# A change to a kernel

A Trainium2 kernel in raw Bass. Each change is traced through the code before it is run; then its result is given, and at the end why.

## The inputs

From the reference program:

~~~python
D_MODEL = 1024
BATCH = 1
SEQ = 256
DEPTH = 1
HEAD_DIM = 64
N_HEADS_FOX = 8
N_HEADS_MOBA = 8
FOX_WIDTH = N_HEADS_FOX * HEAD_DIM
MOBA_WIDTH = N_HEADS_MOBA * HEAD_DIM
MIX_WIDTH = FOX_WIDTH + MOBA_WIDTH
IN_WIDTH = 3 * FOX_WIDTH + 3 * MOBA_WIDTH + N_HEADS_FOX
Q_BLOCK = 128
MOBA_BLOCK = 256
MOBA_TOPK = 3
MOBA_Q_CHUNK = 64
NUM_BUCKETS = 32
MAX_DISTANCE = 128
N_EXPERTS = 32
TOP_K = 4
D_EXPERT = D_MODEL
SWIGLU_LIMIT = 7.0
SWIGLU_ALPHA = 1.702
EXPERT_ROW_BLOCK = 128
RMS_EPS = 1e-6
D_FF = 2816
F_GROUPS = 4
F_GROUP_CH = 128
F_WIDTH = F_GROUPS * F_GROUP_CH
DA_HEADS = 4
DA_HEAD_DIM = 64
DA_V_DIM = 2 * DA_HEAD_DIM
QK_WIDTH = DA_HEADS * 2 * DA_HEAD_DIM
V_WIDTH = DA_HEADS * DA_V_DIM
GATE_WIDTH = 2 * D_MODEL
IN_WIDTH_2 = F_WIDTH + 2 * QK_WIDTH + V_WIDTH + GATE_WIDTH
REL_BUCKETS = 32
REL_MAX_DIST = 128
NORM_EPS = 1e-6
SUBLN_EPS = 1e-5
_drawn_inputs = setup_inputs
def setup_inputs(seed=0):
    out = dict(first_inputs(seed))
    for name, value in second_inputs(seed + 1).items():
        if name != "x":
            out[name + "_2"] = value
    return out
def setup_inputs(seed=0):
    import zlib
    import numpy as np
    out = dict(_drawn_inputs(seed))
    spreads = {}
    factors = {'g_post_ffn': 3.39,
     'b_router': 2.841,
     'b_gate_up': 8.0,
     'b_down': 8.0,
     'ffn1_norm_2': 6.884,
     'mix_norm_2': 4.402,
     'lambda_q2_2': 37.52,
     'lambda_k2_2': 200.0,
     'subln_g_2': 179.325,
     'ffn2_norm_2': 29.562,
     'final_norm_2': 22.516,
     'rel_bias_2': 7.101,
     'lambda_k1_2': 4.118}
    for name, (base, spread) in spreads.items():
        noise = np.random.default_rng([zlib.crc32(name.encode()), seed]).standard_normal(out[name].shape)
        drawn = base * np.exp(spread * noise) if base else spread * noise
        out[name] = jnp.asarray(drawn.astype(out[name].dtype))
    for name, factor in factors.items():
        out[name] = (out[name] * factor).astype(out[name].dtype)
    return out
~~~

## The kernel

This version passes the check below. Parts that the changes do not touch are left out, as marked.

~~~python
import math
from contextlib import ExitStack
import concourse.bass as bass
import numpy as np
from concourse import mybir
F32 = mybir.dt.float32
F32R = mybir.dt.float32r
I32 = mybir.dt.int32
U32 = mybir.dt.uint32
ALU = mybir.AluOpType
ACT = mybir.ActivationFunctionType
AX = mybir.AxisListType.X
P = 128
T = 256
TT = T // P
D = 1024
KT = D // P
HALF = 512
DH = 64
NHEAD = 16
NE = 32
TOPK = 4
CH = 32
# ... lines 24 to 26 left out
QC = D // QUARTERS
GR = P
NGR = T // GR
DFF = 2816
FT = DFF // P
# ... lines 32 to 42 left out
R_C, R_GPM, R_GPF, R_F1, R_MN, R_F2, R_ADA, R_SUB, R_END = 0, 8, 16, 24, 32, 40, 48, 96, 97
# ... lines 44 to 64 left out
def two_blocks(nc, a, const1, const2, out):
    with ExitStack() as ctx:
        def sb(name, cols, parts=P, dt=F32):
            return ctx.enter_context(nc.sbuf_tensor(name, [parts, cols], dt))
        def last_address(cols):
            return nc.sbuf_base - 4 * cols
        def part(name, address, off, cols):
            return nc.alloc_sbuf_tensor_at(name, [P, cols], F32R, offset=address + 4 * off)
        sems = {}
        def sem(name):
            if name not in sems:
                sems[name] = ctx.enter_context(nc.semaphore(name))
            return sems[name]
        PS = ctx.enter_context(nc.psum_tensor("PS", [P, 8, HALF], F32))
        ring = sb("ring", SLOTS * SLAB)
        ring_at = last_address(SLOTS * SLAB)
        X = sb("X", TT * D)[:, :].rearrange("p (t d) -> p t d", t=TT)
# ... lines 82 to 93 stand in the diff
        VALS = sb("vals", 32 * 4)
        VC = sb("veccols", 104)
        AB = sb("adacols", 32)
        ST = sb("stats", 96)
        COND = sb("cond", 8)
# ... lines 99 to 101 left out
        def area(off, *shape, parts=P):
            n = int(np.prod(shape))
            assert off + n <= ARENA_COLS
            v = arena[0:parts, off:off + n]
            if len(shape) == 2:
                v = v.rearrange("p (a b) -> p a b", a=shape[0])
            elif len(shape) == 3:
                v = v.rearrange("p (a b c) -> p a b c", a=shape[0], b=shape[1])
            return v
        ident = K1[:, :]
        ones = ONES[:, :]
# ... lines 113 to 116 left out
        ADA_BANK = (6, 6, 7, 7, 7, 7)
# ... lines 118 to 125 left out
        MASK = area(12672, P)
        FLIP = area(12800, P)
        WF = area(15320, KT, CH)
        FPART = area(15576, T)
        BCOL = area(16384, 1)
        FOUR_ID = area(16352, CH)
        CUM_PARTS = [part(f"cum_{n}", arena_at, o, T)[:, :] for n, o in (("high", 12992), ("low", 12288))]
        ID_R, MASK_R = (part(n, arena_at, o, P)[:, :] for n, o in (("ident_r", 12544), ("mask_r", 12672)))
        TURNED = area(15576, QC)
        GB = [area(15840, 2, QC), XNf[:, 768:768 + 2 * QC].rearrange("p (a b) -> p a b", a=2)]
        OH = area(4096, T, parts=NE)
        RB1 = area(4352, 8, parts=NE)
        VROWS = area(4480, P, parts=R_END)
        BK = area(12752, TT, T)
        FEX = area(10240, 3, 16)
# ... lines 141 to 143 left out
        HID = [area(o, KT, CH) for o in (11264, 9408, 12288)]
# ... lines 145 to 148 left out
        BGU_PARTS = [part(f"bgu_{n}", arena_at, 7680 + HALF * j, HALF)[:, :] for j, n in enumerate(("high", "low"))]
        ROW_ID = area(8704, QUARTERS, NE + 1)
        XTE = [[HTf[:, QC * (INL * b + c):QC * (INL * b + c + 1)].rearrange("p (k j) -> p k j", k=KT)
                for c in range(INL)] for b in range(2)]
        SEL = area(9216, TT, CH * INL)
# ... lines 154 to 159 left out
        ESEL = [part(f"expert_rows_{j}", arena_at, 8960 + P * j, P)[:, :].rearrange("p (t i) -> p t i", t=QUARTERS)
# ... lines 161 to 173 left out
        POS_RAW, POS_HI, POS_LO = (HTf[:, 260 * j:260 * j + NP].bitcast(I32) for j in range(3))
        POS_HF, POS_LF = (HTf[:, 780 + 260 * j:780 + 260 * j + NP] for j in range(2))
        REL, BKX = area(13272, TT, T), area(14808, TT, T)
        RTMP = HTf[:, 0:TT * T].rearrange("p (a b) -> p a b", a=TT)
        GS = area(4096, KT, T)
        HH = part("hidden_high", arena_at, 6144, FT * T)[:, :].rearrange("p (k t) -> p k t", k=FT)
# ... lines 180 to 185 stand in the diff
        WHf = part("weights_high", ring_at, 0, 4 * D)
        WLf = part("weights_low", ring_at, 4 * D, 4 * D)
        FNR = area(0, D)
        SGB = area(4096, KT, 2, T)
        DIFF_BANKS = ((0, 1), (2, 3))
        ID_R2 = part("ident_r2", arena_at, 14336, P)[:, :]
        BIAS_PARTS = [part(f"bias_{n}", arena_at, o, 4 * TT * T)[:, :].rearrange("p (h t k) -> p h t k", h=4, t=TT)
                      for n, o in (("high", 14464), ("low", 0))]
# ... lines 194 to 206 left out
        MERGED = part("merged_parts", arena_at, 4096, 2 * KT * T)[:, :].rearrange("p (k a t) -> p k a t", k=KT, a=2)
# ... lines 208 to 210 left out
        WIN2, WFA, WOUT2, FF2 = FF1 + 9, FF1 + 13, FF1 + 15, FF1 + 16
        N_SLABS = FF2 + 9
        stream = [*range(MOE0), *range(FF1, WIN2 + 2), WOUT2, *range(WIN2 + 2, WOUT2), *range(FF2, N_SLABS)]
# ... lines 214 to 242 left out
        for part, g in enumerate(ADA):
# ... lines 244 to 247 left out
        for base, n in ((FF1, "ffn1"), (FF2, "ffn2")):
            for j in range(3):
                w = min(D, DFF - j * D)
                sources[base + 2 * j] = rows(a[n + "_wg_2"][0], 0, KT, j * D, w)
                sources[base + 2 * j + 1] = rows(a[n + "_wu_2"][0], 0, KT, j * D, w)
                sources[base + 6 + j] = rows(a[n + "_wd_2"][0], j * KT, w // P, 0, D)
        for j in range(4):
            sources[WIN2 + j] = rows(a["w_in_2"][0], 0, KT, j * D, D)
        sources[WFA] = rows(a["w_fourier_out_2"][0], 0, 4, 0, D)
# ... lines 257 to 263 stand in the diff
            return len(pieces) - 1
        def piece_views(p):
            slab, kind, k0, n0 = pieces[p]
            nk, n = (KT, P) if kind == "T" else (2, HALF)
            o = D * (p % 4)
            high, low = (w[:, o:o + D].rearrange("p (k n) -> p k n", k=nk)
                         for w in ((WHf1, WLf1) if slab < MOE0 else (WHf, WLf)))
            return slab_view(slab)[:, k0:k0 + nk, n0:n0 + n], high, low
        def unit(kind, slab, n0, eng, op, dst, tt=0, gate_tile=None, gate=0, guard=0):
            made[eng] += 1
            u = dict(i=len(units), kind=kind, slab=slab, n0=n0, eng=eng, op=op, dst=dst, tt=tt, gate_tile=gate_tile,
                     gate=gate, guard=guard, ordinal=made[eng], pieces=[])
            if kind == "T":
                u["pieces"] = [piece(slab, kind, 0, n0)]
            elif tt == 0:
                u["pieces"] = [piece(slab, kind, k, n0) for k in range(0, KT, 2)]
            else:
# ... lines 281 to 286 stand in the diff
        def q_units(slab, n0, dst, op):
            for j in range(4):
                unit("T", slab, n0 + j * P, "AD"[j % 2], op, dst[:, j, :])
        def v_units(slab, n0, dst):
            for tt in range(TT):
                unit("tok", slab, n0, "AD"[tt], "copy", dst[:, tt, :], tt=tt)
        m0 = mark()
        q_units(WIN[0], 0, QT[0], "scale")
        q_units(WIN[0], HALF, KTT[0], "copy")
        v_units(WIN[1], 0, V[0])
        q_units(WIN[1], HALF, QT[1], "scale")
        q_units(WIN[2], 0, KTT[1], "copy")
# ... lines 299 to 301 left out
        PIECES0 = len(pieces)
        wo1_pieces = [piece(WOUT, "tok", k, h * HALF) for k in range(0, KT, 2) for h in range(2)]
        wo1_done = len(pieces)
        down_pieces = []
        def ffn_units(base):
# ... lines 307 to 313 stand in the diff
                    used[t] = FT * len(down_pieces) + j * KT + t + 1
            down_pieces.append([[piece(base + 6 + j, "tok", k, h * HALF) for k in range(0, min(KT, FT - j * KT), 2)
                                 for h in range(2)] for j in range(3)])
        ffn_units(FF1)
        m2 = mark()
        v_units(WIN2, 0, U2)
        mu = mark()
        q_units(WIN2, HALF, QT2, "scale")
        q_units(WIN2 + 1, 0, KT2, "copy")
        v_units(WIN2 + 1, HALF, V2)
        mv = mark()
# ... lines 325 to 332 stand in the diff
        ffn_units(FF2)
        m4 = mark()
        down_done = [dp[2][-1] + 1 for dp in down_pieces]
# ... lines 336 to 338 left out
        for p, (slab, *_) in enumerate(pieces):
# ... lines 340 to 362 left out
        def chunks(eng, count, e, body, counted):
            body(done(e, 0), 0)
            def level(c):
                if c == INL:
                    return
                with eng.If(count > CH * c):
# ... lines 369 to 380 left out
        def last_piece(u):
            return next(n for n in (PIECES0, wo1_done, PIECESV, PIECES1, len(pieces)) if u["pieces"][-1] < n) - 1
# ... lines 383 to 398 left out
        def _(sp):
# ... lines 400 to 421 left out
            def load(g):
# ... lines 423 to 431 left out
                src = sources[g]
                dst = slab_view(g)[:, 0:src.shape[1], 0:src.shape[2]]
                if g == WIN[0]:
                    sp.dma_start(dst[:, :, 0:HALF], src[:, :, 0:HALF]).then_inc(sem("win_half"), 16)
                    dst, src = dst[:, :, HALF:D], src[:, :, HALF:D]
                sp.dma_start(dst, src).then_inc(slot_full[slot_of[g]], 16)
            def small(dst, src, s):
                sp.dma_start(dst, src).then_inc(sem(s), 16)
# ... lines 440 to 480 left out
        def _(pool):
            def load(dst, src, s):
                with nc.allow_non_contiguous_dma(reason="a few small vectors"):
                    pool.dma_start(dst, src).then_inc(sem(s), 16)
# ... lines 485 to 504 left out
            def gate_spread(n, dst):
                pool.wait_ge(sem("ada_row"), 3 if n == 0 else 6)
                for t in range(QUARTERS):
                    pool.dma_start(gate_dram[n:n + 1, t * QC:(t + 1) * QC], GB[n][CH * t:CH * t + 1, 0, :]).then_inc(sem("gg_out"), 16)
# ... lines 509 to 520 left out
            def link(ins):
                step[0] += 1
                ins.then_inc(sem("pool_step"), 1)
                pool.wait_ge(sem("pool_step"), step[0])
# ... lines 525 to 540 left out
        def _(act):
            def load(dst, src, s):
                act.dma_start(dst, src).then_inc(sem(s), 16)
            for r, n in ((R_C, "c"), (R_GPM, "g_pre_mix"), (R_GPF, "g_pre_ffn"), (R_F1, "ffn1_norm_2"), (R_MN, "mix_norm_2"),
                         (R_F2, "ffn2_norm_2"), (R_ADA, "b_ada"), (R_SUB, "subln_g_2")):
                rows_of = a[n].rearrange("o (k p) -> (o k) p", p=P)
                load(VROWS[r:r + rows_of.shape[0]], rows_of, "vec_in")
            load(K1[:, :], const1[:, C_ID:C_ID + P], "k_in")
            load(OH, const1[0:NE, C_OH:C_OH + T], "oh_in")
            load(RB1, a["rel_bias"], "oh_in")
            load(IOTA[:, :], const1[:, C_IOTA:C_IOTA + P], "tri_in")
            load(TRI, const1[:, C_TRI:C_TRI + 2 * T].rearrange("p (t n) -> p t n", t=TT), "tri_in")
            def f(out_, in_, func=ACT.Copy, **kw):
                return nc.scalar.activation(out_, in_, func, **kw)
            root_loads = [0]
            def load_root():
                o = 90 + root_loads[0]
                f(ST[0:1, o:o + 1], ones[0:1, 0:1], ACT.Sqrt)
                root_loads[0] += 1
            split = [0]
            def split_until(p):
                while split[0] <= p:
                    q = split[0]
                    if q == 0:
                        act.wait_ge(sem("win_half"), 16)
                    elif q == 4 or pieces[q][0] != pieces[q - 1][0]:
                        slab_wait(act, pieces[q][0])
                    if q >= 4:
                        act.wait_ge(sem("piece_mm"), q - 3)
# ... lines 570 to 592 stand in the diff
                if scale is not None:
                    norm_columns(k, scale, bias)
            def norm_rows(k, tt):
                if k:
# ... lines 597 to 602 left out
            def norm_columns(k, scale, bias):
                if k >= 2:
                    if k > 2:
                        split_until(split[0] + 1)
                    for kt in range(KT):
                        act.wait_ge(sem("norm_turned"), KT // 2 * k + kt // 2 + 1)
                        f(HTH[:, kt, :], PS[:, kt // 2, (kt % 2) * T:(kt % 2 + 1) * T],
                          scale=scale[:, kt:kt + 1]).then_inc(sem("ht_high"), 1)
                    return
                for n, kt in enumerate((2, 3, 6, 7)):
                    act.wait_ge(sem("norm_turned"), KT // 2 * k + kt // 2 + 1)
                    src = PS[:, kt // 2, (kt % 2) * T:(kt % 2 + 1) * T]
                    if n == 0 and bias is not None:
                        act.wait_ge(sem("ada_cols"), 2 * (k + 1))
                    if bias is None:
                        ins = f(HT[:, kt, :], src, scale=scale[:, kt:kt + 1])
                    else:
                        ins = f(HT[:, kt, :], src, ACT.Identity, scale=scale[:, kt:kt + 1], bias=bias[:, kt:kt + 1])
                    ins.then_inc(sem("ht_A"), 1)
                if k == 0:
                    for half in range(2):
# ... lines 624 to 626 left out
                        f(HTH1[:, ks, :], HT[:, ks, :]).then_inc(sem("ht1_high"), 1)
            def post_norm_and_norm(k, n, scale, bias):
                for tt in range(TT):
# ... lines 630 to 636 left out
                    act.wait_ge(sem("post_ms"), TT * k + tt + 1)
                    f(ST[:, 14 + tt:15 + tt], ST[:, 12 + tt:13 + tt], ACT.Sqrt).then_inc(sem("post_root"), 1)
                    if k:
                        split_until(split[0])
# ... lines 641 to 647 stand in the diff
            act.wait_ge(sem("wf_in"), 32)
# ... lines 649 to 657 stand in the diff
                f(MIXH[:, j, :], PS[:, MIX_BANK[j], 0:T]).then_inc(sem("mix_high"), 1)
            act.wait_ge(sem("buckets"), 1)
            split_at = {3: 0, 5: 2, 6: 3}
            for p in range(NHEAD // 2 + 1):
# ... lines 662 to 665 left out
                if p < NHEAD // 2:
# ... lines 667 to 671 left out
                    for qt in range(TT):
                        keys = slice(P * qt, P * (2 * qt + 1))
                        for n, bank in enumerate(SCORE_BANKS[b]):
                            c = slice(2 * qt + n, 2 * qt + n + 1)
                            ins = f(PR[b][:, n, keys], PS[:, bank, keys], ACT.Exp, bias=m[:, c], accum_out=total_of[:, c])
# ... lines 677 to 684 left out
                if p in split_at:
                    split_until(PIECES0 + split_at[p])
            split_until(PIECES0 + 5)
# ... lines 688 to 690 left out
            split_until(wo1_done - 1)
# ... lines 692 to 696 left out
            for tt in range(TT):
                f(RT[:, tt, 16:20], RT[:, tt, 0:4], ACT.Exp, bias=RT[:, tt, 24:25],
                  accum_out=RT[:, tt, 25:26])
                f(RT[:, tt, 32:64], LG[:, tt, :], ACT.Exp, bias=RT[:, tt, 24:25]).then_inc(sem("router_exp"), 1)
# ... lines 701 to 708 left out
            def gate(n, c):
                act.wait_ge(sem("gate_min"), n)
                act.wait_ge(sem("gated"), n - 1)
                f(SIG, GC, ACT.Sigmoid, scale=1.702).then_inc(sem("sig"), 1)
# ... lines 713 to 720 left out
            with act.Fori(0, NE // ACT_TURN) as i:
                for q in range(ACT_TURN):
                    e = i * ACT_TURN + q
                    n = load_count(act, e)
                    chunks(act, n, e, gate, [sem("sig")])
# ... lines 726 to 744 left out
            f(ST[0:1, 76:78], ST[0:1, 74:76], ACT.Exp).then_inc(sem("lam_exp"), 1)
# ... lines 746 to 749 left out
            for t in range(8 + 2):
# ... lines 751 to 756 left out
                if t < 8:
# ... lines 758 to 764 left out
                    for c in range(2):
                        ins = f(PD[b][:, c, :], PS[:, DIFF_BANKS[t % 2][c], 0:T], ACT.Exp,
# ... lines 767 to 778 left out
            f(OT[:, 2:4, :], PS[:, 7, :].rearrange("p (h t) -> p h t", h=2), scale=ST[:, 73:74]).then_inc(sem("sub_sb"), 1)
            copy_units(HALF_GATES, m3[0])
# ... lines 781 to 783 left out
            split_until(wo_done - 1)
            load_root()
            norm(4, VC[:, R_F2:R_F2 + 8], None)
            copy_units(m3[0], m4[0])
            split_until(len(pieces) - 1)
# ... lines 789 to 791 left out
        def _(pe):
            mm = nc.tensor.matmul
            def three(out_, lhs, rhs, first, last, **kw):
# ... lines 795 to 800 stand in the diff
                for k in range(2):
                    ins = three(PS[:, bank, :], [x[:, kt0 + k, t0] for x in parts], (high[:, k, :], low[:, k, :]),
                                first and k == 0, last and k == 1, skip_group_check=True)
                return ins
            def tok_piece(p, parts, kt0, bank_of, first, last):
                pe.wait_ge(sem("split_low"), p + 1)
                for tt in range(TT):
                    ins = tok_rows(p, tt, parts, kt0, bank_of(tt), first, last)
# ... lines 809 to 821 left out
            def unit_products(u0, u1, x, fresh=None):
                for u in units[u0:u1]:
                    new = fresh is not None and u["i"] - u0 < (1 if u["kind"] == "T" else 2)
                    if u["i"] >= 4:
                        prev = units[u["i"] - 4]
                        pe.wait_ge(sem("unit_" + prev["eng"]), prev["ordinal"])
                    if u["kind"] == "T":
                        p = u["pieces"][0]
                        pe.wait_ge(sem("split_low"), p + 1)
                        _, high, low = piece_views(p)
# ... lines 832 to 839 stand in the diff
                            if new:
                                pe.wait_ge(sem("ht_low"), KT * (fresh - 2) + max(2 * n + 2, 4))
                            tok_piece(p, x, 2 * n, lambda tt: (u["i"] - 1 + tt) % 4, n == 0, n == 3)
            def turn_norm(k):
                for tt in range(TT):
                    pe.wait_ge(sem("xn"), TT * k + tt + 1)
                    for kt in range(KT):
                        o = (kt % 2) * T + tt * P
                        ins = nc.tensor.transpose(PS[:, kt // 2, o:o + P], XN[:, tt, kt * P:(kt + 1) * P], ident)
# ... lines 849 to 856 left out
            def ada_rows(part):
# ... lines 858 to 860 left out
                bank = ADA_BANK[part]
# ... lines 862 to 864 left out
                for k in range(KT):
                    for t in range(QUARTERS):
                        dst = PS[CH * t:CH * (t + 1), bank, 0:QC]
                        ins = mm(dst if wide else dst.rearrange("p (j i) -> p j i", j=KT), COND[:, k:k + 1].to_broadcast([P, CH]),
                                 w[:, k, t * QC:(t + 1) * QC] if wide else mixed[:, k, :, t, :], start=k == 0, stop=k == KT - 1)
# ... lines 870 to 880 stand in the diff
            pe.wait_ge(sem("ht_A"), 4)
            pe.wait_ge(sem("ht_D"), 4)
            def few_columns(bank, w):
                for k in range(KT):
                    t = k % QUARTERS
                    ins = mm(PS[CH * t:CH * (t + 1), bank, 0:T], w[:, k, :], HT[:, k, :], start=k < QUARTERS, stop=k >= QUARTERS)
                return ins
            pe.wait_ge(sem("wf_in"), 32)
            few_columns(7, WF).then_inc(sem("f_part_mm"), 1)
# ... lines 890 to 896 stand in the diff
            unit_products(m0[0] + 4, FORGET_SUM, (HTH1, HTL))
            pe.wait_ge(sem("forget_log"), 1)
            pe.wait_ge(sem("tri_in"), 32)
            for tt in range(TT):
# ... lines 901 to 911 stand in the diff
                    pe.wait_ge(sem("att_exp"), p - 1)
                if p == 4:
                    pe.wait_ge(sem("toep_in"), 16)
                for qt in range(TT):
                    keys = P * (qt + 1)
                    into = [PS[:, b, P * qt:P * qt + keys] for b in banks]
                    for n in range(2):
                        o = slice(DH * n, DH * (n + 1))
                        mm(into[n], QT[kind][o, j, qt * P:(qt + 1) * P], KTT[kind][o, j, 0:keys], start=True, stop=False)
                    for n in range(2):
                        h = 2 * p + n
                        if kind == 0:
                            for half in CUM_PARTS:
                                mm(into[n], ID_R[:, h:h + 1].to_broadcast([P, P]), half[:, 0:keys], start=False, stop=False)
                            ins = mm(into[n][:, qt * P:keys], ID_R, MASK_R, start=False, stop=True)
                        else:
                            ins = mm(into[n], FLIP, TOEP[:, h - 8, T - keys:T], start=False, stop=True)
                ins.then_inc(sem("att_mm"), 1)
            def mix(p):
# ... lines 931 to 934 left out
                for seg, (kt, to, first, last) in enumerate(((0, slice(0, P), True, True), (0, slice(P, T), True, False),
                                                             (1, slice(P, T), False, True))):
                    for n in range(2):
                        ins = mm(PS[DH * n:DH * (n + 1), MIX_BANK[p], to], V[kind][:, kt, col + DH * n:col + DH * (n + 1)],
                                 PRT[:, n, seg * P:(seg + 1) * P], start=first, stop=last)
                ins.then_inc(sem("att_mixed"), 1)
            def turn_pair(p):
# ... lines 942 to 944 left out
                for n in range(2):
                    for c in range(3):
                        ins = nc.tensor.transpose(PS[:, 2 + n, c * P:(c + 1) * P], PR[p % 2][:, n, c * P:(c + 1) * P], ident)
# ... lines 948 to 999 left out
            mm(PS[0:1, 5, 2 * NE:3 * NE], ones[:, 0:1], MK[:, 1, :], start=False, stop=True).then_inc(sem("rank_mm"), 1)
# ... lines 1001 to 1018 left out
            def half_products(ready, places, half, b, c, esel, quarter):
                if half == 0:
                    for n, rows_ in enumerate(BGU_PARTS):
                        mm(PS[:, c % INL, :], esel.rearrange("p t i -> p (t i)"), rows_, start=n == 0, stop=False,
                           skip_group_check=True)
# ... lines 1024 to 1062 left out
            def down(of):
                ready, places = of
# ... lines 1065 to 1150 left out
            def down_products(b):
                for j, slab_pieces in enumerate(down_pieces[b]):
                    pe.wait_ge(sem("hid_low"), FT * b + min(FT, KT * (j + 1)))
# ... lines 1154 to 1165 left out
            pe.wait_ge(sem("unit_A"), mu[1])
            pe.wait_ge(sem("unit_D"), mu[2])
# ... lines 1168 to 1182 left out
            pe.wait_ge(sem("unit_A"), mv[1])
            pe.wait_ge(sem("unit_D"), mv[2])
            pe.wait_ge(sem("diff_ready"), 2)
            pe.wait_ge(sem("four_sb"), 4)
            mm(PS[:, 7, 0:1], ones[0:1, :], ST[0:1, 79:80], start=True, stop=True).then_inc(sem("lam_mm"), 1)
# ... lines 1188 to 1233 left out
            for j in range(KT):
                if j >= 4:
                    pe.wait_ge(sem("merged"), j - 3)
                for br, src in enumerate((YT, OT)):
                    w = slab_view(WFA + br)
                    for k in range(4):
                        ins = mm(PS[:, 4 + j % 4, br * T:(br + 1) * T], w[:, k, j * P:(j + 1) * P], src[:, k, :],
# ... lines 1241 to 1245 left out
            unit_products(m3[0], m4[0], (HTH, HTL), fresh=4)
            down_products(1)
        @block.vector
        def _(dve):
            v = nc.vector
            step = [0]
            def link(ins):
                step[0] += 1
                ins.then_inc(sem("dve_step"), 1)
                dve.wait_ge(sem("dve_step"), step[0])
            def stt(out_, in0, scalar, in1, op0, op1):
                return v.scalar_tensor_tensor(out=out_, in0=in0, scalar=scalar, in1=in1, op0=op0, op1=op1)
            split = [0]
            def split_until(p):
                while split[0] <= p:
                    q = split[0]
                    dve.wait_ge(sem("split_high"), q + 1)
                    if q >= 4:
                        dve.wait_ge(sem("piece_mm"), q - 3)
                    w, high, low = piece_views(q)
                    v.tensor_tensor(low, w, high, ALU.subtract).then_inc(sem("split_low"), 1)
                    split[0] += 1
            def hidden_low(tile, n):
                dve.wait_ge(sem("hid_high"), n + 1)
                v.tensor_tensor(HL[:, n % FT, :], tile, HH[:, n % FT, :], ALU.subtract).then_inc(sem("hid_low"), 1)
# ... lines 1271 to 1290 stand in the diff
                    dve.wait_ge(*u["ready"])
                    if u["op"] == "scale":
                        ins = v.tensor_scalar(u["dst"], src, DH ** -0.5, None, ALU.mult)
                    else:
                        ins = v.tensor_copy(u["dst"], src)
                    ins.then_inc(sem("unit_D"), 1)
                if waiting:
                    hidden_low(*waiting)
            def row_scale(k, tt):
                n = TT * k + tt + 1
                dve.wait_ge(sem("norm_ssq"), n)
                v.tensor_scalar(ST[:, 2 + tt:3 + tt], ST[:, tt:tt + 1], 1.0 / D, 1e-6, ALU.mult, ALU.add).then_inc(sem("norm_ms"), 1)
# ... lines 1303 to 1307 left out
            def norm(k, scale, bias, add=None):
                for tt in range(TT):
                    if add is not None:
                        add(tt)
# ... lines 1312 to 1315 left out
                norm_columns(k, scale, bias)
            def norm_columns(k, scale, bias):
                if k < 2:
                    dve.wait_ge(sem("ada_cols"), 2 * (k + 1))
                if k >= 2:
                    split_until(split[0] + 1)
                    for kt in range(KT):
                        dve.wait_ge(sem("ht_high"), KT * (k - 2) + (kt | 1) + 1)
                        stt(HTL[:, kt, :], PS[:, kt // 2, (kt % 2) * T:(kt % 2 + 1) * T], scale[:, kt:kt + 1],
                            HTH[:, kt, :], ALU.mult, ALU.subtract).then_inc(sem("ht_low"), 1)
                    return
                for kt in (0, 1, 4, 5):
                    dve.wait_ge(sem("norm_turned"), KT // 2 * k + kt // 2 + 1)
                    src = PS[:, kt // 2, (kt % 2) * T:(kt % 2 + 1) * T]
# ... lines 1330 to 1334 left out
                if k == 0:
                    for half in range(2):
                        dve.wait_ge(sem("ht1_high"), half + 1)
                        ks = slice(half * KT // 2, (half + 1) * KT // 2)
                        v.tensor_tensor(HTL[:, ks, :], HT[:, ks, :], HTH1[:, ks, :], ALU.subtract).then_inc(sem("ht1_low"), 1)
            def post_norm_rows(k, gg, tt):
# ... lines 1341 to 1353 left out
                v.tensor_scalar(m, m, 1.0 / D, 1e-6, ALU.mult, ALU.add).then_inc(sem("post_ms"), 1)
# ... lines 1355 to 1357 left out
                stt(X[:, tt, :], XN[:, tt, :], r, X[:, tt, :], ALU.mult, ALU.add).then_inc(sem("x_ver"), 1)
            def add_result(weight, n, whole, count):
                def add(tt):
# ... lines 1361 to 1369 left out
            def expert_row(tile, e):
                v.tensor_copy(tile, ROW_ID[:, :, bass.ds(e, 1)].to_broadcast([P, QUARTERS, CH])).then_inc(sem("esel"), 1)
            def distances():
# ... lines 1373 to 1377 left out
                for tt in range(TT):
                    ins = v.tensor_scalar(REL[:, tt, :], POS_HF[:, 0:T], POS_HF[:, T + tt:T + tt + 1], 65536.0,
                                          ALU.subtract, ALU.mult)
                link(ins)
                for tt in range(TT):
                    ins = stt(REL[:, tt, :], POS_LF[:, 0:T], POS_LF[:, T + tt:T + tt + 1], REL[:, tt, :], ALU.subtract, ALU.add)
                link(ins)
                link(v.tensor_scalar(BKX, REL, 0.0, 16.0, ALU.is_gt, ALU.mult))
                link(v.tensor_scalar(RTMP, BKX, 0.125, -1.0, ALU.mult, ALU.add))
                link(v.tensor_tensor(REL, REL, RTMP, ALU.mult))
            def buckets(n0, n1):
                for step_at in TWO_SIDED[n0:n1]:
                    link(stt(BKX, REL, float(step_at), BKX, ALU.is_ge, ALU.add))
            def ada_row(part, n):
# ... lines 1392 to 1394 left out
                link(v.tensor_tensor(b, PS[:, ADA_BANK[part], 0:QC], b, ALU.add))
                v.tensor_tensor(b, b, g, ALU.mult).then_inc(sem("ada_row"), 1)
            def ada_cols(part):
# ... lines 1398 to 1403 left out
                bias = VC[:, R_ADA + 8 * part:R_ADA + 8 * part + 8]
                dst = AB[:, 8 * (n - 1):8 * n]
                ins = v.tensor_tensor(dst, TURNED.rearrange("p (j r) -> p j r", r=CH)[:, :, 0], bias, ALU.add)
                if part in (1, 4):
                    link(ins)
# ... lines 1409 to 1430 stand in the diff
                copy_units(m0[0] + 2 * n, m0[0] + 2 * n + 2)
                buckets(6 + 3 * n, 9 + 3 * n)
            dve.sem_inc(sem("buckets"), 1)
# ... lines 1434 to 1453 stand in the diff
                v.tensor_tensor(HTH[:, j, :], PS[:, MIX_BANK[j], 0:T], MIXH[:, j, :], ALU.subtract).then_inc(sem("mix_low"), 1)
            parts_at = {1: (ada_row, 2, 0), 3: (ada_cols, 3), 5: (ada_cols, 4), 8: (ada_row, 5, 1)}
            split_at = {3: 0, 5: 2, 6: 3}
            for p in range(NHEAD // 2 + 1):
# ... lines 1458 to 1481 left out
                if p in split_at:
                    split_until(PIECES0 + split_at[p])
            v.memset(ROW_ID[:, :, NE:NE + 1], 0.0)
            link(v.tensor_copy(ROW_ID[:, :, 0:NE], ident.rearrange("p (t e) -> p t e", t=QUARTERS)))
            expert_row(ESEL[0], 0)
            split_until(PIECES0 + 5)
            mix_low(NHEAD // 2 - 1)
            dve.wait_ge(sem("bgu_high"), 1)
            v.tensor_tensor(BGU_PARTS[1], BGU_RAW, BGU_PARTS[0], ALU.subtract).then_inc(sem("bgu_low"), 1)
# ... lines 1491 to 1522 left out
            v.tensor_reduce(MK, EQ.rearrange("p t k e -> p t e k"), AX, ALU.add).then_inc(sem("chosen"), 1)
# ... lines 1524 to 1558 left out
            def gates(e, b):
# ... lines 1560 to 1566 left out
            def products(n, c):
# ... lines 1568 to 1579 left out
                stt(ga, UC, 1.0, ga, ALU.add, ALU.mult).then_inc(sem("product"), 1)
# ... lines 1581 to 1584 left out
            with dve.Fori(0, NE // DVE_TURN) as i:
                for q in range(DVE_TURN):
# ... lines 1587 to 1589 left out
                    chunks(dve, n, e, gates(e, q % 2), [sem("sel_gates")])
# ... lines 1591 to 1624 left out
            for h in range(4):
                copy_units(m1[0] + 10 + h if h else m1[0], m1[0] + 11 + h)
                high, low = BIAS_PARTS
# ... lines 1628 to 1630 left out
            v.tensor_copy(ID_R2, ident).then_inc(sem("diff_ready"), 1)
# ... lines 1632 to 1642 left out
            v.tensor_scalar(ST[0:1, 79:80], ST[0:1, 78:79], -1.0, -LAMBDA_INIT, ALU.mult, ALU.add).then_inc(sem("diff_ready"), 1)
# ... lines 1644 to 1650 left out
            split_until(PIECESV + 2)
            for t in range(8 + 1):
# ... lines 1653 to 1659 left out
                if t >= 1:
# ... lines 1661 to 1665 left out
                    stt(pr[:, 0, :], pr[:, 0, :], r[:, 0:1], pr[:, 1, :], ALU.mult, ALU.add).then_inc(sem("diff_norm"), 1)
            dve.wait_ge(sem("sub_sums"), 8)
            v.tensor_scalar(ST[:, 48:56], ST[:, 40:48], 1.0 / P, 1e-5, ALU.mult, ALU.add).then_inc(sem("sub_scales"), 1)
# ... lines 1669 to 1673 left out
                                          ST[:, 64 + 4 * qt + h:65 + 4 * qt + h], None, ALU.mult)
                ins.then_inc(sem("sub_scales"), 1)
            copy_units(mv[0], HALF_GATES)
            dve.wait_ge(sem("sub_turned"), 1)
# ... lines 1678 to 1684 stand in the diff
            for j in range(KT):
                dve.wait_ge(sem("branches_mm"), j + 1)
                if j:
                    dve.wait_ge(sem("merged"), j)
                link(v.tensor_tensor(MG, PS[:, 4 + j % 4, :], SGB[:, j, :, :].rearrange("p a b -> p (a b)"), ALU.mult))
                v.tensor_tensor(MSUM[j % 2], MG[:, 0:T], MG[:, T:2 * T], ALU.add).then_inc(sem("merged"), 1)
# ... lines 1691 to 1693 left out
            split_until(wo_done - 1)
            norm(4, VC[:, R_F2:R_F2 + 8], None, add_result(1.0, 3, "piece_mm", wo_done))
            copy_units(m3[0], m4[0])
            split_until(len(pieces) - 1)
            add = add_result(0.5, 4, "piece_mm", down_done[1])
            for tt in range(TT):
                add(tt)
# ... lines 1701 to 1703 left out
                stt(XN[:, tt, :], X[:, tt, :], ST[:, 6 + tt:7 + tt], FNR, ALU.mult, ALU.mult).then_inc(sem("result_ready"), 1)
# ... lines 1705 to 1721 left out
~~~

## The check

Each version is built for the chip and then run in the instruction-level simulator with its race detector on. The run must end, and the outputs must be finite and agree with the reference within bounds. A version can fail by a data race, a semaphore race, a deadlock, NaN or inf, wrong values, a read of memory that it has not written, or a refusal by the build. The simulator fills memory that was never written with NaN and refuses most reads of bytes that still belong to an earlier tile. The race detector takes semaphore waits and drains, with what follows from them, as order. Queue order serves between TensorE's matmuls and transposes, except in the row-tile case below; on another engine it does not order a compute instruction's write after an earlier compute instruction's read, whatever the distance. It also counts as data races, when nothing orders them, two engines on one PSUM bank and 32-partition quadrant, reads included; two matmuls from different row tiles of one tiling mode into one bank and quadrant; and two Pool instructions in which different Q7 cores both read or both write the same 16 partitions, the cores being counted from each operand's start partition. A wait on an engine's compute instruction covers its earlier compute instructions. Most reads of SBUF or PSUM bytes last written under another tensor's name are refused, padding included.

## Change 1, to the kernel above

~~~diff
--- before.py
+++ after.py
@@ -82,12 +82,12 @@
         XNf = sb("XN", TT * D)
         xn_at = last_address(TT * D)
         XN = XNf[:, :].rearrange("p (t d) -> p t d", t=TT)
-        HTf = sb("HT", KT * T)
-        ht_at = last_address(KT * T)
-        HT = HTf[:, :].rearrange("p (k t) -> p k t", k=KT)
         ARENA_COLS = 16512
-        arena = sb("arena", ARENA_COLS)
-        arena_at = last_address(ARENA_COLS)
+        rows_and_arena = sb("arena", KT * T + ARENA_COLS)
+        ht_at = last_address(KT * T + ARENA_COLS)
+        arena_at = ht_at + 4 * KT * T
+        HTf, arena = rows_and_arena[:, 0:KT * T], rows_and_arena[:, KT * T:KT * T + ARENA_COLS]
+        HT = HTf.rearrange("p (k t) -> p k t", k=KT)
         K1 = sb("ident", P)
         IOTA = sb("iota", P)
         ONES = sb("ones", P)
@@ -180,6 +180,7 @@
         HL = part("hidden_low", ring_at, SLAB, FT * T)[:, :].rearrange("p (k t) -> p k t", k=FT)
         HTH = part("ht_high", ht_at, 0, KT * T)[:, :].rearrange("p (k t) -> p k t", k=KT)
         HTL = part("ht_low", arena_at, 2048, KT * T)[:, :].rearrange("p (k t) -> p k t", k=KT)
+        HT_PAIR = part("ht_pair", ht_at, 0, 3 * KT * T)[:, :].rearrange("p (a k t) -> p a k t", a=3, k=KT)[:, 0::2]
         HTH1 = part("ht_high_1", xn_at, 0, KT * T)[:, :].rearrange("p (k t) -> p k t", k=KT)
         WHf1 = part("weights_high_1", ring_at, 3 * SLAB, 4 * D)
         WLf1 = part("weights_low_1", ring_at, 3 * SLAB + 4 * D, 4 * D)
@@ -257,7 +258,10 @@
         sources[WFA + 1] = rows(a["w_attn_out_2"][0], 0, 4, 0, D)
         sources[WOUT2] = rows(a["w_out_2"][0], 0, KT, 0, D)
         units = []
-        made = {"A": 0, "D": 0}
+        made = {"A": 0, "D": 0, "curve": 0, "second": 0}
+        SUMMED = ("silu", "sigmoid", "mul")
+        def second_of(u):
+            return area((8192 if u["op"] == "sigmoid" else 11776) + T * (u["i"] % 4), T)
         pieces = []
         def piece(slab, kind, k0, n0):
             pieces.append((slab, kind, k0, n0))
@@ -281,6 +285,12 @@
                 u["pieces"] = units[-1]["pieces"]
             u["ready"] = (sem("piece_mm"), u["pieces"][-1] + 1)
             units.append(u)
+            if op in SUMMED:
+                made["second"] += 1
+                u["second"] = made["second"]
+            if op in ("silu", "sigmoid"):
+                made["curve"] += 1
+                return made["curve"]
             return made[eng]
         def mark():
             return len(units), made["A"], made["D"]
@@ -307,7 +317,7 @@
             used = [0] * KT
             for j in range(3):
                 n = min(KT, FT - j * KT)
-                gates = [unit("T", base + 2 * j, t * P, "A", "silu", GS[:, t, :], guard=used[t]) for t in range(n)]
+                gates = [unit("T", base + 2 * j, t * P, "D", "silu", GS[:, t, :], guard=used[t]) for t in range(n)]
                 for t in range(n):
                     unit("T", base + 2 * j + 1, t * P, "D", "mul", FT * len(down_pieces) + j * KT + t,
                          gate_tile=GS[:, t, :], gate=gates[t])
@@ -325,8 +335,9 @@
         PIECESV = len(pieces)
         for j in range(2):
             for t in range(KT):
-                unit("T", WIN2 + 2 + j, t * P, "A", "sigmoid", SGB[:, t, j, :])
+                unit("T", WIN2 + 2 + j, t * P, "D", "sigmoid", SGB[:, t, j, :])
         m3 = mark()
+        curves_done = made["curve"]
         HALF_GATES = mv[0] + KT
         wo_pieces = [piece(WOUT2, "tok", k, h * HALF) for k in range(0, KT, 2) for h in range(2)]
         PIECES1 = wo_done = len(pieces)
@@ -570,23 +581,37 @@
                     w, high, _ = piece_views(q)
                     f(high, w).then_inc(sem("split_high"), 1)
                     split[0] += 1
+            def finish(u):
+                act.wait_ge(sem("unit_D"), u["ordinal"])
+                if u["op"] == "mul":
+                    f(HH[:, u["dst"] % FT, :], u["gate_tile"]).then_inc(sem("hid_high"), 1)
+                else:
+                    f(u["dst"], u["dst"], {"silu": ACT.Silu, "sigmoid": ACT.Sigmoid}[u["op"]]).then_inc(sem("unit_curve"), 1)
             def copy_units(u0, u1):
+                waiting = None
                 for u in units[u0:u1]:
                     split_until(min(u["pieces"][-1] + 3, last_piece(u)))
-                    if u["op"] == "mul":
-                        act.wait_ge(sem("unit_D"), u["ordinal"])
-                        f(HH[:, u["dst"] % FT, :], u["gate_tile"]).then_inc(sem("hid_high"), 1)
+                    if u["op"] in SUMMED:
+                        act.wait_ge(*u["ready"])
+                        f(second_of(u), PS[:, u["i"] % 4, T:2 * T]).then_inc(sem("unit_second"), 1)
+                        if waiting is not None:
+                            finish(waiting)
+                        waiting = u
+                        continue
+                    if waiting is not None:
+                        finish(waiting)
+                        waiting = None
                     if u["eng"] != "A":
                         continue
                     src = PS[:, u["i"] % 4, 0:(T if u["kind"] == "T" else HALF)]
                     act.wait_ge(*u["ready"])
-                    if u["guard"]:
-                        act.wait_ge(sem("hid_low"), u["guard"])
                     if u["op"] == "scale":
                         ins = nc.scalar.mul(u["dst"], src, DH ** -0.5)
                     else:
-                        ins = f(u["dst"], src, {"copy": ACT.Copy, "silu": ACT.Silu, "sigmoid": ACT.Sigmoid}[u["op"]])
+                        ins = f(u["dst"], src)
                     ins.then_inc(sem("unit_A"), 1)
+                if waiting is not None:
+                    finish(waiting)
             def norm(k, scale, bias):
                 for tt in range(TT):
                     norm_rows(k, tt)
@@ -641,7 +666,7 @@
                     norm_rows(n, tt)
                 norm_columns(n, scale, bias)
             act.wait_ge(sem("veccols"), 1)
-            f(COND[:, :], VC[:, 0:8], ACT.Sigmoid).then_inc(sem("cond_sig"), 1)
+            f(COND[:, :], VC[:, 0:8], ACT.Sigmoid).then_inc(sem("curve_A"), 1)
             norm(0, AB[:, 8:16], AB[:, 0:8])
             copy_units(m0[0], m0[0] + 2)
             act.wait_ge(sem("f_part_mm"), 1)
@@ -649,9 +674,9 @@
             f(FPART, PS[:, 7, 0:T], ACT.Identity, bias=BCOL).then_inc(sem("f_part"), 1)
             copy_units(m0[0] + 2, FORGET)
             act.wait_ge(sem("forget_dve"), 1)
-            f(FEX[:, 2, :], FEX[:, 0, :], ACT.Exp, scale=-1.0).then_inc(sem("forget_act"), 1)
+            f(FEX[:, 2, :], FEX[:, 0, :], ACT.Exp, scale=-1.0).then_inc(sem("curve_A"), 1)
             act.wait_ge(sem("forget_dve"), 2)
-            f(FEX[:, 0, :], FEX[:, 2, :], ACT.Ln).then_inc(sem("forget_act"), 1)
+            f(FEX[:, 0, :], FEX[:, 2, :], ACT.Ln).then_inc(sem("curve_A"), 1)
             copy_units(FORGET, m1[0])
             def mix_high(j):
                 act.wait_ge(sem("att_mixed"), j + 1)
@@ -795,6 +820,10 @@
                 mm(out_, lhs[0], rhs[0], start=first, stop=False, **kw)
                 mm(out_, lhs[0], rhs[1], start=False, stop=False, **kw)
                 return mm(out_, lhs[1], rhs[0], start=False, stop=last, **kw)
+            def pair(bank, high, low, k, first, last):
+                mm(PS[:, bank, :].rearrange("p (a t) -> p a t", a=2), high, HT_PAIR[:, :, k, :], start=first, stop=False,
+                   skip_group_check=True)
+                return mm(PS[:, bank, 0:T], low, HT_PAIR[:, 0, k, :], start=False, stop=last, skip_group_check=True)
             def tok_rows(p, tt, parts, kt0, bank, first, last):
                 _, high, low = piece_views(p)
                 t0 = slice(tt * P, (tt + 1) * P)
@@ -832,8 +861,11 @@
                         for k in range(KT):
                             if new:
                                 pe.wait_ge(sem("ht_low"), KT * (fresh - 2) + max(k + 1, 2))
-                            ins = three(PS[:, u["i"] % 4, 0:T], (high[:, k, :], low[:, k, :]), [part[:, k, :] for part in x],
-                                        k == 0, k == KT - 1)
+                            if u["op"] in SUMMED:
+                                ins = pair(u["i"] % 4, high[:, k, :], low[:, k, :], k, k == 0, k == KT - 1)
+                            else:
+                                ins = three(PS[:, u["i"] % 4, 0:T], (high[:, k, :], low[:, k, :]), [part[:, k, :] for part in x],
+                                            k == 0, k == KT - 1)
                         ins.then_inc(sem("piece_mm"), 1)
                     elif u["tt"] == 1:
                         for n, p in enumerate(u["pieces"]):
@@ -870,11 +902,10 @@
                 ins.then_inc(sem("ada_rows_mm"), 1)
             pe.wait_ge(sem("vec_in"), 16 * 8)
             pe.wait_ge(sem("k_in"), 16)
-            nc.tensor.transpose(PS[:, 7, 0:R_END], VROWS, ident[0:R_END, 0:R_END]).then_inc(sem("vec_mm"), 1)
+            nc.tensor.transpose(PS[:, 7, 0:R_END], VROWS, ident[0:R_END, 0:R_END]).then_inc(sem("opening_mm"), 1)
             pe.wait_ge(sem("oh_in"), 32)
-            mm(PS[0:8, 5, 0:T], RB1, OH, start=True, stop=True).then_inc(sem("trow_mm"), 1)
-            pe.wait_ge(sem("cond"), 1)
-            pe.wait_ge(sem("ones"), 1)
+            mm(PS[0:8, 5, 0:T], RB1, OH, start=True, stop=True).then_inc(sem("opening_mm"), 1)
+            pe.wait_ge(sem("opening_D"), 3)
             turn_norm(0)
             for part in range(2):
                 ada_rows(part)
@@ -890,7 +921,7 @@
             pe.wait_ge(sem("ht1_low"), 2)
             unit_products(m0[0], m0[0] + 4, (HTH1, HTL))
             pe.wait_ge(sem("f_part"), 1)
-            pe.wait_ge(sem("four_id"), 1)
+            pe.wait_ge(sem("opening_D"), 2)
             for tt in range(TT):
                 ins = mm(PS[:, 7, tt * 8:tt * 8 + 8], FPART[:, tt * P:(tt + 1) * P], FOUR_ID[:, 0:8], start=True, stop=True)
             ins.then_inc(sem("forget_mm"), 1)
@@ -901,11 +932,11 @@
                 ins = mm(PS[0:8, 7, 0:T], FEX[:, 1, tt * 8:tt * 8 + 8], TRI[:, tt, :], start=tt == 0, stop=tt == 1)
             ins.then_inc(sem("forget_mm"), 1)
             unit_products(FORGET_SUM, m1[0], (HTH1, HTL))
-            pe.wait_ge(sem("cum"), 1)
+            pe.wait_ge(sem("att_ready"), 2)
             pe.wait_ge(sem("unit_A"), m1[1])
             pe.wait_ge(sem("unit_D"), m1[2])
             pe.wait_ge(sem("mask_in"), 32)
-            pe.wait_ge(sem("masks"), 1)
+            pe.wait_ge(sem("att_ready"), 1)
             def scores(p):
                 kind, j, banks = p // 4, p % 4, SCORE_BANKS[p % 2]
                 if p >= 2:
@@ -1271,20 +1302,26 @@
             def copy_units(u0, u1):
                 waiting = None
                 for u in units[u0:u1]:
-                    if u["op"] != "mul":
-                        if waiting:
-                            hidden_low(*waiting)
-                            waiting = None
-                        split_until(min(u["pieces"][-1] + 3, last_piece(u)))
-                    if u["op"] == "mul":
-                        dve.wait_ge(*u["ready"])
-                        dve.wait_ge(sem("unit_A"), u["gate"])
-                        v.tensor_tensor(u["gate_tile"], PS[:, u["i"] % 4, 0:T], u["gate_tile"], ALU.mult).then_inc(sem("unit_D"), 1)
-                        split_until(min(u["pieces"][-1] + 3, last_piece(u)))
-                        if waiting:
-                            hidden_low(*waiting)
-                        waiting = (u["gate_tile"], u["dst"])
+                    if u["op"] != "mul" and waiting:
+                        hidden_low(*waiting)
+                        waiting = None
+                    split_to, first = min(u["pieces"][-1] + 3, last_piece(u)), PS[:, u["i"] % 4, 0:T]
+                    if u["op"] in SUMMED:
+                        second = second_of(u)
+                        dve.wait_ge(sem("unit_second"), u["second"])
+                        if u["op"] == "mul":
+                            link(v.tensor_tensor(second, first, second, ALU.add))
+                            dve.wait_ge(sem("unit_curve"), u["gate"])
+                            v.tensor_tensor(u["gate_tile"], second, u["gate_tile"], ALU.mult).then_inc(sem("unit_D"), 1)
+                        else:
+                            v.tensor_tensor(u["dst"], first, second, ALU.add).then_inc(sem("unit_D"), 1)
+                        split_until(split_to)
+                        if u["op"] == "mul":
+                            if waiting:
+                                hidden_low(*waiting)
+                            waiting = (u["gate_tile"], u["dst"])
                         continue
+                    split_until(split_to)
                     if u["eng"] != "D":
                         continue
                     src = PS[:, u["i"] % 4, 0:(T if u["kind"] == "T" else HALF)]
@@ -1409,22 +1446,22 @@
                     g = VC[:, R_GPM:R_GPM + 8] if part == 1 else VC[:, R_GPF:R_GPF + 8]
                     ins = stt(dst, dst, 1.0, g, ALU.add, ALU.mult)
                 ins.then_inc(sem("ada_cols"), 1)
-            v.memset(ones, 1.0).then_inc(sem("ones"), 1)
+            v.memset(ones, 1.0).then_inc(sem("opening_D"), 1)
             distances()
-            dve.wait_ge(sem("vec_mm"), 1)
+            dve.wait_ge(sem("opening_mm"), 1)
             v.tensor_copy(VC[:, 0:R_END], PS[:, 7, 0:R_END]).then_inc(sem("veccols"), 1)
             dve.wait_ge(sem("k_in"), 16)
             link(v.tensor_tensor(FOUR_ID, ident[:, 0:CH], ident[:, CH:2 * CH], ALU.add))
             link(v.tensor_tensor(FOUR_ID, FOUR_ID, ident[:, 2 * CH:3 * CH], ALU.add))
-            v.tensor_tensor(FOUR_ID, FOUR_ID, ident[:, 3 * CH:4 * CH], ALU.add).then_inc(sem("four_id"), 1)
-            dve.wait_ge(sem("trow_mm"), 1)
+            v.tensor_tensor(FOUR_ID, FOUR_ID, ident[:, 3 * CH:4 * CH], ALU.add).then_inc(sem("opening_D"), 1)
+            dve.wait_ge(sem("opening_mm"), 2)
             v.tensor_copy(TROW[:, 0:T], PS[0:8, 5, 0:T])
             link(v.memset(TROW[:, T:384], NEG))
             dve.sem_inc(sem("trow_ready"), 1)
             dve.wait_ge(sem("veccols"), 1)
             link(v.tensor_scalar(ST[:, 73:74], VC[:, R_SUB:R_SUB + 1], 1.0 - LAMBDA_INIT, None, ALU.mult))
-            dve.wait_ge(sem("cond_sig"), 1)
-            v.tensor_tensor(COND[:, :], COND[:, :], VC[:, 0:8], ALU.mult).then_inc(sem("cond"), 1)
+            dve.wait_ge(sem("curve_A"), 1)
+            v.tensor_tensor(COND[:, :], COND[:, :], VC[:, 0:8], ALU.mult).then_inc(sem("opening_D"), 1)
             buckets(0, 6)
             norm(0, AB[:, 8:16], AB[:, 0:8])
             for n in range(3):
@@ -1434,20 +1471,20 @@
             dve.wait_ge(sem("trow_out"), 16)
             v.tensor_copy(ID_R, ident)
             dve.wait_ge(sem("mask_in"), 32)
-            v.tensor_copy(MASK_R, MASK).then_inc(sem("masks"), 1)
+            v.tensor_copy(MASK_R, MASK).then_inc(sem("att_ready"), 1)
             dve.wait_ge(sem("forget_mm"), 1)
             link(v.tensor_scalar(FEX[:, 1, :], PS[:, 7, 0:16], 0.0, None, ALU.min))
             stt(FEX[:, 0, :], PS[:, 7, 0:16], 0.0, FEX[:, 1, :], ALU.max, ALU.subtract).then_inc(sem("forget_dve"), 1)
-            dve.wait_ge(sem("forget_act"), 1)
+            dve.wait_ge(sem("curve_A"), 2)
             v.tensor_scalar(FEX[:, 2, :], FEX[:, 2, :], 1.0, None, ALU.add).then_inc(sem("forget_dve"), 1)
-            dve.wait_ge(sem("forget_act"), 2)
+            dve.wait_ge(sem("curve_A"), 3)
             v.tensor_tensor(FEX[:, 1, :], FEX[:, 1, :], FEX[:, 0, :], ALU.subtract).then_inc(sem("forget_log"), 1)
             copy_units(FORGET, FORGET_SUM)
             dve.wait_ge(sem("forget_mm"), 2)
             dve.wait_ge(sem("cum_zero"), 2)
             high, low = (half[0:8] for half in CUM_PARTS)
             link(v.tensor_scalar(high, PS[0:8, 7, 0:T], -1.0, None, ALU.mult))
-            stt(low, PS[0:8, 7, 0:T], -1.0, high, ALU.mult, ALU.subtract).then_inc(sem("cum"), 1)
+            stt(low, PS[0:8, 7, 0:T], -1.0, high, ALU.mult, ALU.subtract).then_inc(sem("att_ready"), 1)
             copy_units(FORGET_SUM, m1[0])
             def mix_low(j):
                 dve.wait_ge(sem("mix_high"), j + 1)
@@ -1678,7 +1715,7 @@
             v.tensor_scalar(OT[:, 0:2, :], PS[:, 6, :].rearrange("p (h t) -> p h t", h=2), ST[:, 73:74], None,
                             ALU.mult).then_inc(sem("sub_sb_D"), 1)
             copy_units(HALF_GATES, m3[0])
-            dve.wait_ge(sem("unit_A"), m3[1])
+            dve.wait_ge(sem("unit_curve"), curves_done)
             def merged_low(j):
                 dve.wait_ge(sem("merged_high"), j + 1)
                 v.tensor_tensor(ML[:, j, :], MSUM[j % 2], MH[:, j, :], ALU.subtract).then_inc(sem("merged_low"), 1)
~~~

### Trace

1. Hunks in order.
- HT and arena become one tensor "arena" of 2048+16512 columns; `ht_at`, `arena_at`, `HTf` and `HT` are re-derived.
- `HT_PAIR` is a new F32R name, "ht_pair", over 6144 columns from `ht_at`, blocks 0 and 2.
- `made` gains "curve" and "second"; `second_of` is a 4-slot scratch at arena 8192 or 11776.
- `unit` numbers the summed units and returns curve counts.
- FFN gates and sigmoid units move from A to D; `curves_done` is added.
- ACT `copy_units` gains `finish`, `unit_second` and `unit_curve`, and drops the `hid_low` guard.
- `cond_sig` and `forget_act` become `curve_A`.
- PE gains `pair`; opening waits become `opening_mm` and `opening_D`; `cum` and `masks` become `att_ready`.
- DVE `copy_units` adds the two PSUM halves. The wait before merging becomes `unit_curve`.

2. Addresses. The tensor has 18560 columns, so `ht_at` is its base and `arena_at = ht_at + 4*2048`. In `HT_PAIR`, block 0 starts at `ht_at`. Block 2 starts 4096 columns on, which is arena column 2048, the start of `HTL`. The block ends at arena column 4096, inside the tensor. The numbers select the intended bytes.

3. Does one merged semaphore admit the wrong increment? `opening_D` is raised by DVE for ones (1), `FOUR_ID` (2) and `COND` (3). PE waits 3 before `turn_norm(0)` and 2 later. `opening_mm` is raised by PE for VROWS (1) and the RB1 product (2). `curve_A` is ACT only: COND 1, Exp 2, Ln 3, matching waits 1, 2, 3. `att_ready` is DVE only: masks 1, cum 2, and PE waits 2 first. Each count has one producer in program order, so these close.

4. PSUM sharing. For a summed unit PE fills bank i%4, columns 0:512, and ACT waits `u["ready"]` before it reads T:2T and raises `unit_second`. DVE reads 0:T only after `dve.wait_ge(sem("unit_second"), u["second"])`, so the two readers are apart. PE reuses the bank after `unit_D` of unit i-4, which implies both reads. No collision arises.

5. Scratch reuse. Unit i+4 writes the slot of unit i after `piece_mm`, and PE was held by `unit_D` of i. For a mul, `link(...)` also orders the sum before its read. The slots 8192..9215 lie just past `SGB` (4096+4096=8192). The slots 11776..12799 lie just past `HH` (6144+22*256=11776). Other tenants there in the second block stand partly in lines left out, so nothing is claimed about them.

6. The removed guard. Tile `GS[:,7]` of j=0 is read by `hidden_low`, then rewritten by DVE at the silu of j=1, t=7. DVE queue order does not protect that. However, the silu at t=7 waits `unit_second`; ACT waited `piece_mm`; PE waited `unit_D` of the silu at t=3, a DVE instruction after the read. The wait covers the earlier ones. Tile 0 is covered by the `link` of later muls. The ACT read into `HH` precedes via `hid_high`. This is ordered.

7. Could the delayed `finish` lock? At the first pair, ACT copies the second half of gate 0, then of gate 1, then finishes gate 0. Gate 1 needs PE only, whose bank wait reaches unit i-4. In the middle, mul 0 waits for the curve of gate 0, already done. Gate 7 is finished once ACT has copied mul 0's second half, well before mul 7. At j=1, DVE's `hidden_low` for the last mul needs `hid_high`, which follows ACT's copy for the next silu. With that silu on piece p+1, ACT first splits to p+4, needing `piece_mm` p+2 at most, the silu's own product, whose `split_low` DVE supplied earlier by `split_until(split_to)` to p+3. For the last unit, `if waiting is not None: finish(waiting)` drains it. No cycle shows. `curves_done` is taken after the sigmoids and equals the 22 FFN1 silus plus 16, which ACT reaches before merging.

8. Arithmetic and operand form. The first product streams `HT_PAIR[:, :, k, :]`, 2x256=512 columns, the one-bank limit given in the Trainium skill's PSUM page. The second adds low times the high part into 0:T. The first has `start` at k=0 and covers the whole bank, so later products accumulate onto set bits. The sum of halves is high·H + high·L + low·H, equal to `three`. A strided free dimension keeps dim 0 as the partitions and is legal.

9. Who writes the bytes read as "ht_pair"? The norm writes `f(HTH[:, kt, :], ...)` under `HTH = part("ht_high", ht_at, ...)`, and `stt(HTL[:, kt, :], ...)` under `HTL = part("ht_low", arena_at, 2048, ...)`. Both definitions stand unchanged, as separate `alloc_sbuf_tensor_at` tensors. Every printed mention of `HT_PAIR` is its definition or a read in `pair`. Nothing printed writes through that name.

10. Is the read reached under that ownership? `ffn_units(FF1)` makes T-kind silu units; PE waits `ht_low`, then takes `if u["op"] in SUMMED: ins = pair(...)` with k=0. It reads columns 0..255 of block 0, last written as "ht_high", and of block 2, last written as "ht_low". The check refuses most reads of bytes last written under another tensor's name. Merging the two parent allocations changes the parent's name to "arena" but not those of the two writers. In contrast, `three` received `x`, that is `(HTH, HTL)`, the writers' own names. No semaphore or later write repairs ownership before this read.

11. Weighing. Counters, banks, guard removal and values hold as traced. The cross-name read is met on every schedule, at the first summed product of FFN1, before any value could differ. The forecast is a refused read. The remaining doubt is whether ownership might be tracked by the parent tensor, which the merge seems to aim for; the stated rule speaks of the name.

Verdict before the run: it reads memory that it has not written, or goes out of bounds (chance of passing: 30 in 100).

### Result

The version read memory that it had not written, or went out of bounds.

~~~text
RuntimeError: Attempt to read data for sbuf tensor ht_pair_62 (id: 32) accessed memory that's potentially conflicting with
  - ht_high_60 (line 72, 
~~~

## Trying a fix

Steps 9 and 10 found it: the reader `ht_pair_62` (id: 32) meets bytes owned by `ht_high_60`, allocated at line 72; the message is cut there. `HTH` and `HTL` must be views of the reader's tensor, so all printed writes and reads share one name.

~~~diff
--- before.py
+++ after.py
@@ -179,7 +179,6 @@
         HH = part("hidden_high", arena_at, 6144, FT * T)[:, :].rearrange("p (k t) -> p k t", k=FT)
         HL = part("hidden_low", ring_at, SLAB, FT * T)[:, :].rearrange("p (k t) -> p k t", k=FT)
-        HTH = part("ht_high", ht_at, 0, KT * T)[:, :].rearrange("p (k t) -> p k t", k=KT)
-        HTL = part("ht_low", arena_at, 2048, KT * T)[:, :].rearrange("p (k t) -> p k t", k=KT)
         HT_PAIR = part("ht_pair", ht_at, 0, 3 * KT * T)[:, :].rearrange("p (a k t) -> p a k t", a=3, k=KT)[:, 0::2]
+        HTH, HTL = HT_PAIR[:, 0, :, :], HT_PAIR[:, 1, :, :]
         HTH1 = part("ht_high_1", xn_at, 0, KT * T)[:, :].rearrange("p (k t) -> p k t", k=KT)
         WHf1 = part("weights_high_1", ring_at, 3 * SLAB, 4 * D)
~~~

The views select the same columns, `ht_at` onward and arena 2048 onward, with the same dtype and shape, so values and semaphores stay as traced. Writers and readers then share "ht_pair". The risk is that the strided read is judged over its whole span, middle block included, or that the refused read hid a clash of the new scratch slots with a tenant in lines left out. Passing is more likely than not. Chance of passing: 77 in 100.

The patched version passed the check.

The run confirms that writers and readers under `ht_pair` satisfy the check, and that neither the strided read nor a scratch tenant, the two risks in the forecast, was refused; the patched version was not run on a chip. The patch changes no address, value, wait or order, so it corrects only the names that the check follows. It gives up no part of the change. No hunk was tested alone, so none is proven by itself.

## Why change 1 failed

The deciding rule is the check's own: most reads of bytes last written under another tensor's name are refused, and the matmul's read in `pair` is one of them. Before the change, `three` read these bytes through `HTH` and `HTL`, the names under which the norm wrote them.

By the code only the checker objects: the bytes hold the intended values, and PE waits on `ht_low`, whose DVE writer waited on `ht_high`.

The trace in hindsight. The forecast was right, and steps 9 and 10 decided it. One detail is looser than the code. Step 7 says ACT's split to p+4 is "needing `piece_mm` p+2 at most, the silu's own product". The split waits `piece_mm` for q-3, which is p+1 at q = p+4: the last mul's product. Only the later `act.wait_ge(*u["ready"])` needs p+2. The conclusion of no cycle stands. Step 10's `ht_low` wait for FFN1 rests on a call that is left out, and step 5 leaves the other tenants of the scratch open. The result settles step 11's doubt: ownership goes by the placed name, not the parent tensor. The patched version keeps the counters, scratch and removed guard, so together these pass the simulator.

To carry over. When a change adds a second placed tensor over bytes that others write, so that one operand can span them, check under which name each byte was last written before the new read. Matching addresses and one shared parent allocation do not meet this check.
